# A change to a kernel

A Trainium2 kernel in Tile for eight cores. Each change is traced through the code before it is run; then its result is given, and at the end why.

## The inputs

From the reference program:

~~~python
D_MODEL = 1024
BATCH = 1
SEQ = 256
DEPTH = 2
N_A_LAYERS = DEPTH // 2
N_B_LAYERS = DEPTH - N_A_LAYERS
N_DENSE_LAYERS = (DEPTH + 1) // 2
N_MOE_LAYERS = DEPTH // 2
A_HEADS = 8
A_HEAD_DIM = D_MODEL // A_HEADS
A_WIDTH = A_HEADS * A_HEAD_DIM
A_CHUNK = 32
B_HEADS = 16
B_KV_HEADS = 4
B_GROUP = B_HEADS // B_KV_HEADS
B_HEAD_DIM = D_MODEL // B_HEADS
CMP_BLOCK = 32
CMP_STRIDE = 16
CMP_HIDDEN = 256
SEL_BLOCK = 32
N_SELECT = 8
WINDOW = 512
Q_BLOCK = 64
N_BRANCH = 3
D_FF = 2816
N_EXPERTS = 8
TOP_K = 2
D_FF_EXPERT = 3584
NORM_EPS = 1e-6
SEL_BIG = 1e9
TINY = 1e-30
kernel_name = "yoco_hgrn2_nsa_moe_trunk"
_drawn_inputs = setup_float32
def setup_float32(seed: int = 0) -> dict:
    key = jax.random.key(0)
    ks = jax.random.split(key, 25)
    dh = B_HEAD_DIM
    kv_cols = 6 * B_KV_HEADS * dh
    nsa_cols = B_HEADS * dh + N_BRANCH * B_HEADS
    return {
        "x": _normal(ks[0], (BATCH, SEQ, D_MODEL), 1.0),
        "norm_mix": 1.0 + _normal(ks[1], (DEPTH, D_MODEL), 0.02),
        "norm_ffn": 1.0 + _normal(ks[2], (DEPTH, D_MODEL), 0.02),
        "hgrn_w_in": _normal(ks[3], (N_A_LAYERS, D_MODEL, 4 * A_WIDTH), D_MODEL ** -0.5),
        "hgrn_w_out": _normal(ks[4], (N_A_LAYERS, A_WIDTH, D_MODEL), A_WIDTH ** -0.5),
        "hgrn_g_norm": 1.0 + _normal(ks[5], (N_A_LAYERS, A_HEAD_DIM), 0.02),
        "hgrn_lb_logits": _normal(ks[6], (N_A_LAYERS, A_WIDTH), 0.5),
        "kv_norm": 1.0 + _normal(ks[7], (D_MODEL,), 0.02),
        "kv_w": _normal(ks[8], (D_MODEL, kv_cols), D_MODEL ** -0.5),
        "cmp_pos_k": _normal(ks[9], (CMP_BLOCK, dh), 0.1),
        "cmp_w1_k": _normal(ks[10], (CMP_BLOCK * dh, CMP_HIDDEN), (CMP_BLOCK * dh) ** -0.5),
        "cmp_w2_k": _normal(ks[11], (CMP_HIDDEN, dh), CMP_HIDDEN ** -0.5),
        "cmp_pos_v": _normal(ks[12], (CMP_BLOCK, dh), 0.1),
        "cmp_w1_v": _normal(ks[13], (CMP_BLOCK * dh, CMP_HIDDEN), (CMP_BLOCK * dh) ** -0.5),
        "cmp_w2_v": _normal(ks[14], (CMP_HIDDEN, dh), CMP_HIDDEN ** -0.5),
        "k_norm": 1.0 + _normal(ks[15], (N_BRANCH, dh), 0.02),
        "nsa_w_in": _normal(ks[16], (N_B_LAYERS, D_MODEL, nsa_cols), D_MODEL ** -0.5),
        "nsa_w_out": _normal(ks[17], (N_B_LAYERS, B_HEADS * dh, D_MODEL), (B_HEADS * dh) ** -0.5),
        "nsa_q_norm": 1.0 + _normal(ks[18], (N_B_LAYERS, dh), 0.02),
        "ffn_w_gu": _normal(ks[19], (N_DENSE_LAYERS, D_MODEL, 2 * D_FF), D_MODEL ** -0.5),
        "ffn_w_down": _normal(ks[20], (N_DENSE_LAYERS, D_FF, D_MODEL), D_FF ** -0.5),
        "moe_router": _normal(ks[21], (N_MOE_LAYERS, D_MODEL, N_EXPERTS), D_MODEL ** -0.5),
        "moe_w_gu": _normal(ks[22], (N_MOE_LAYERS, N_EXPERTS, D_MODEL, 2 * D_FF_EXPERT), D_MODEL ** -0.5),
        "moe_w_down": _normal(ks[23], (N_MOE_LAYERS, N_EXPERTS, D_FF_EXPERT, D_MODEL), D_FF_EXPERT ** -0.5),
    }
def setup_float32(seed=0):
    import zlib
    import numpy as np
    out = dict(_drawn_inputs(seed))
    spreads = {}
    factors = {'hgrn_g_norm': 3.165,
     'kv_norm': 5.166,
     'cmp_pos_k': 5.886,
     'k_norm': 4.073,
     'nsa_q_norm': 8.0,
     'cmp_pos_v': 7.895}
    for name, (base, spread) in spreads.items():
        noise = np.random.default_rng([zlib.crc32(name.encode()), seed]).standard_normal(out[name].shape)
        drawn = base * np.exp(spread * noise) if base else spread * noise
        out[name] = __import__('jax').numpy.asarray(drawn.astype(out[name].dtype))
    for name, factor in factors.items():
        out[name] = (out[name] * factor).astype(out[name].dtype)
    return out
def setup_inputs():
    return {k: jnp.asarray(v).astype(jnp.bfloat16) for k, v in setup_float32(0).items()}
~~~

## The kernel

This version passes the check below. Parts that the changes do not touch are left out, as marked.

~~~python
import numpy as np
import concourse.bass as bass
import concourse.tile as tile
from concourse import mybir
F32 = mybir.dt.float32
F16 = mybir.dt.float16
BF = mybir.dt.bfloat16
AF = mybir.ActivationFunctionType
ALU = mybir.AluOpType
AX = mybir.AxisListType
# ... lines 11 to 16 stand in the diff
        "hgrn_w_out": (None, None, a),
        "nsa_w_out": (None, None, a),
        "ffn_w_down": (None, a, None),
        "moe_w_down": (None, None, a, None),
    }
def scan_consts():
    u = np.arange(128)[:, None]
    t = np.arange(128)[None, :]
    m = np.zeros((128, 2, 8, 128), np.float32)
    m[:, 0, 0] = u > t
    m[:, 1, 0] = u <= t
    msk = np.zeros((128, 8, 128), np.float32)
    for i, L in enumerate(LEVELS):
        b = (t // (2 * L)) * 2 * L + L - 1
        right = (t % (2 * L)) >= L
        m[:, 0, 1 + i] = m[:, 1, 1 + i] = np.where(right, (u > b) & (u <= t), (u > t) & (u <= b))
        s = u
        msk[:, i] = (s // (2 * L) == t // (2 * L)) & ((s % (2 * L)) < L) & right
    msk[:, 7] = u == t
    return m, msk
def kernel(tc, ins, outs, dbg=None):
    nc = tc.nc
    I = {k: v for k, v in ins.items()}
    out = outs[0]
    pid = nc.sync.partition_id()
# ... lines 42 to 48 stand in the diff
    blk = np.kron(np.eye(2), np.ones((64, 64)))
    c16 = nc.inline_tensor(np.concatenate([eye, blk / 64], 1).astype(np.float16), name="c16")
    cbf = nc.inline_tensor(np.concatenate([eye, np.ones((128, 128)) / 128, np.ones((128, 128)) / 1024, blk / 64], 1).astype(bf), name="cbf")
    q_i = np.arange(128)[:, None]
    d0 = q_i - np.arange(128)[None]
    d1 = q_i + 128 - np.arange(256)[None]
# ... lines 55 to 61 stand in the diff
    vt[:31, 0] = 0
    c_vt = nc.inline_tensor(vt, name="c_vt")
    mm = nc.tensor.matmul
# ... lines 65 to 80 stand in the diff
            nc.sync.dma_start(out=o, in_=i)
        def grp(l):
            for i, (o, a, b) in enumerate(l):
# ... lines 84 to 118 stand in the diff
            dma(vec1[41:44, hh * 64:(hh + 1) * 64], I["k_norm"][:, :])
# ... lines 120 to 167 stand in the diff
        hvf = K.tile([128, 8], F32, name="hvf")
        pos = K.tile([128, 2, 16], BF, name="pos")
        p = ps([128, 8], BF)
        tr(p[:], vec0[:], idb[0:8, 0:8])
        V.tensor_copy(gf[:, 0, :], p[:])
# ... lines 173 to 178 stand in the diff
        xn = S.tile([128, 2, 1024], F16, name="xn")
        xnT = S.tile([128, 8, 256], F16, name="xnT")
        for j in range(2):
            act(junk[:], x[:, j, :], AF.Square, accum_out=ss[:, j, 0:1])
            rstd(r0[:, j:j + 1], ss[:, j, 0:1], ss[:, j, 1:2], 1.0 / 1024)
            V.tensor_scalar(xn[:, j, :], x[:, j, :], r0[:, j:j + 1], None, ALU.mult)
            p = ps([128, 8, 128], F16)
            for k in range(8):
                tr(p[:, k, :], xn[:, j, k * 128:(k + 1) * 128], id16)
            V.tensor_tensor(xnT[:, :, j * 128:(j + 1) * 128], p[:], gf[:, 0, :].unsqueeze(2).to_broadcast([128, 8, 128]), ALU.mult)
# ... lines 189 to 191 left out
        for k in range(8):
            mm(pA[:, 0:256], lhsT=wh[:, k, 1, :], rhs=xnT[:, k, :], start=k == 0, stop=k == 7)
# ... lines 194 to 213 left out
        logf = S.tile([128, 2, 128], F16, name="logf")
# ... lines 215 to 218 left out
        V.tensor_scalar(kt[:], pA[:, 0:256], -1.0, 0.0, ALU.mult, ALU.min)
        V.tensor_tensor(kt[:], kt[:], L[:, 0:256], ALU.subtract)
        act(keyT[:], kt[:], AF.Exp)
        sg = S.tile([128, 2, 256], F32, name="sg")
        V.scalar_tensor_tensor(sg[:], pC[:], 0.0, v3(L[:, 512:1024]), ALU.min, ALU.subtract)
        act(sg[:], sg[:], AF.Exp)
        qT = S.tile([128, 256], F16, name="qT")
        gs = S.tile([128, 256], F32, name="gs")
        V.tensor_tensor(qT[:], pC[:, 0, :], sg[:, 0, :], ALU.mult)
        V.scalar_tensor_tensor(gs[:], pC[:, 1, :], hvf[:, 0:1], sg[:, 1, :], ALU.mult, ALU.mult)
        vt_ = S.tile([128, 2, 128], F16, name="vt_")
        V.tensor_copy(vt_[:], pB[:, :, 128:256])
        E = S.tile([128, 2, 8, 128], F16, name="E")
        QL = S.tile([128, 2, 8, 128], F16, name="QL")
        KL = S.tile([128, 2, 8, 128], F16, name="KL")
# ... lines 234 to 240 stand in the diff
            V.tensor_tensor(KL[:, j], E[:, j], keyT[:, tt].unsqueeze(1).to_broadcast([128, 8, 128]), ALU.mult)
        sc = S.tile([128, 2, 8, 128], F16, name="sc")
        sx = S.tile([128, 128], F16, name="sx")
        px = ps([128, 128])
        mm(px[:], lhsT=KL[:, 0, 0, :], rhs=QL[:, 1, 0, :], start=True, stop=True)
        A.copy(sx[:], px[:])
        for j in range(2):
            tt = slice(j * 128, (j + 1) * 128)
            for half in range(2):
                p = ps([128, 4, 128])
                for i in range(4):
                    lv = half * 4 + i
                    if lv < 7:
                        mm(p[:, i, :], lhsT=KL[:, j, 1 + lv, :], rhs=QL[:, j, 1 + lv, :], start=True, stop=True)
# ... lines 255 to 259 left out
        sqo = S.tile([128, 256], BF, name="sqo")
        act(sqo[:], po[:], AF.Square)
        pm = ps([128, 256])
        mm(pm[:], lhsT=on128, rhs=sqo[:], start=True, stop=True)
        rl = K.tile([128, 256], F32, name="rl")
        rr = S.tile([128, 256], F32, name="rr")
        rstd(rr[:], pm[:], rl[:])
        og = S.tile([128, 256], F32, name="og")
        o16 = S.tile([128, 256], F16, name="o16")
        V.tensor_tensor(og[:], po[:], gs[:], ALU.mult)
        V.tensor_tensor(o16[:], og[:], rr[:], ALU.mult)
        def allgather(src, name, shape=None, dt=F16, pool=None):
            dst = (pool or S).tile(shape or [128, 8, 256], dt, name=name)
            with tc.collective(replica_groups=G8, shared_outs=[dst[:]], sems=1) as cc:
                (r,) = cc.sems
# ... lines 275 to 283 stand in the diff
        xoT = K.tile([128, 256], F32, name="xoT")
        V.tensor_copy(xoT[:], pxo[:].rearrange("p a b -> p (a b)"))
        def outproj(w, src, resid, n):
            p = ps([128, 256])
            for k in range(8):
                mm(p[:], lhsT=w[:, k, :], rhs=src[:, k, :], start=k == 0, stop=k == 7)
            h16 = K.tile([128, 256], F16, name="h16_" + n)
            hf = K.tile([128, 256], F32, name="hf_" + n)
# ... lines 292 to 298 stand in the diff
            sq = S.tile([128, 8, 256], BF, name="sq" + n)
            act(sq[:, 0:3], h[:, 0:3], AF.Square)
            V.tensor_tensor(sq[:, 3:8], h[:, 3:8], h[:, 3:8], ALU.mult)
            return sq
        def bcast_ms(sq):
            p = ps([128, 256])
            for k in range(8):
                mm(p[:], lhsT=on1024, rhs=sq[:, k, :], start=k == 0, stop=k == 7)
# ... lines 307 to 315 stand in the diff
        rb = S.tile([128, 256], F32, name="rb")
        aT = S.tile([128, 3, 256], F16, name="aT")
        for b, (o, n) in enumerate(blocks):
            p = ps([128, 2, 256])
            pgu.append(p)
            grp([(p[0:n, s, :], wgf[:, k, s, o:o + n], h1ag[:, k, :]) for k in range(8) for s in range(2)])
# ... lines 322 to 327 stand in the diff
            V.tensor_tensor(gu[0:n, b], pgu[b][0:n], rb[0:n, :].unsqueeze(1).to_broadcast([n, 2, 256]), ALU.mult)
            act(sl_[0:n, b], gu[0:n, b, 0, :], AF.Silu)
            V.tensor_tensor(aT[0:n, b], sl_[0:n, b], gu[0:n, b, 1, :], ALU.mult)
        pd = [ps([128, 2, 256]) for _ in range(4)]
        for b, (o, n) in enumerate(blocks):
            for db in range(8):
                mm(pd[db // 2][:, db % 2, :], lhsT=wd[0:n, b, db * 128:(db + 1) * 128], rhs=aT[0:n, b], start=(b == 0 and db % 2 == 0), stop=(b == 2 and db % 2 == 1), skip_group_check=True)
        part = S.tile([128, 8, 256], F16, name="part")
        for i in range(4):
            if i % 2:
                A.copy(part[:, 2 * i:2 * i + 2], pd[i][:])
            else:
                V.tensor_copy(part[:, 2 * i:2 * i + 2], pd[i][:])
        def a2a_sum(part, n):
            rec = S.tile([128, 8, 256], F16, name="rec" + n)
            with tc.collective(replica_groups=G8, shared_outs=[rec[:]], sems=1) as cc:
                (r,) = cc.sems
                inc = cc.remote_dma_broadcast_einops(rec[:], part[:], remote_sem=r, rearrange="R p S f -> S p R f")
                cc.wait_inc(r, inc, acquire=[rec[:]])
            p = ps([128, 256])
# ... lines 348 to 353 stand in the diff
        V.tensor_tensor(h2_16[:], p[:], h1[:], ALU.add)
        V.tensor_tensor(h2[:], p[:], h1[:], ALU.add)
        if dbg == "h1":
# ... lines 357 to 391 stand in the diff
        rb2 = S.tile([128, 256], F32, name="rb2")
# ... lines 393 to 399 stand in the diff
        sqb = S.tile([128, 3, 256], BF, name="sqb")
        act(sqb[:, 0:2], pk[0][:], AF.Square)
        act(sqb[:, 2], pq[:], AF.Square)
        pn = ps([128, 2, 256])
        mm(pn[:], lhsT=blb, rhs=sqb[:, 0:2], start=True, stop=True)
        pn2 = ps([128, 256])
        mm(pn2[:], lhsT=blb, rhs=sqb[:, 2], start=True, stop=True)
        V.tensor_tensor(tk[:, 0:2], pn[:], epsms[:].unsqueeze(1).to_broadcast([128, 2, 256]), ALU.add)
        V.tensor_tensor(tk[:, 2], pn2[:], epsms[:], ALU.add)
        act(tk[:], tk[:], AF.Ln)
        act(tk[:], tk[:], AF.Exp, scale=-0.5)
        for c in range(2):
            V.scalar_tensor_tensor(KT[:, c], pk[0][:, c], hvf[:, 2 + c:3 + c], tk[:, c], ALU.mult, ALU.mult)
        V.scalar_tensor_tensor(qN[:], pq[:], qg[:, 0:1], tk[:, 2], ALU.mult, ALU.mult)
        a2 = S.tile([128, 2, 128], F16, name="a2")
        for i in range(2):
            for hh in range(2):
                pp = slice(hh * 64, (hh + 1) * 64)
                V.tensor_tensor(a2[pp, i, :], pk[1][pp, i, hh::2], rb2[pp, hh::2], ALU.mult)
        pr_ = ps([128, 2])
        grp([(pr_[:, j:j + 1], sq2[:, k, j * 128:(j + 1) * 128], on1024[:, 0:1]) for k in range(8) for j in range(2)])
        rt = S.tile([128, 2], F32, name="rt")
        rt2 = K.tile([128, 2], F32, name="rt2")
# ... lines 423 to 433 stand in the diff
        ph = ps([128, 4, 15])
        grp([(ph[:, i * 2 + jb, :], w1[:, i, m_, jb * 128:(jb + 1) * 128], a2[:, i, m_:m_ + 113:8]) for i in range(2) for jb in range(2) for m_ in range(16)])
# ... lines 436 to 438 left out
        V.tensor_tensor(hx[:], ph[:], hb[:].unsqueeze(2).to_broadcast([128, 4, 15]), ALU.add)
        V.tensor_scalar(he[:], hx[:], -80.0, None, ALU.max)
        act(he[:], he[:], AF.Exp, scale=-1.0)
        V.tensor_scalar(he[:], he[:], 1.0, None, ALU.add)
        V.reciprocal(he[:], he[:])
        V.tensor_tensor(hid[:], hx[:], he[:], ALU.mult)
# ... lines 445 to 454 left out
        pcn = ps([128, 15])
# ... lines 456 to 462 left out
        nm = S.tile([128, 4, 3], F32, name="nm")
# ... lines 464 to 499 left out
        o2 = S.tile([128, 256], F16, name="o2")
        PT = S.tile([128, 4, 5, 128], F16, name="PT")
        for h in range(2):
            for t in range(2):
# ... lines 504 to 509 left out
                if u % 2:
                    A.copy(PT[:, u, 0:n], p[:, 0:n])
# ... lines 512 to 514 left out
                mm(p2[:], lhsT=Pc[:, u, :], rhs=dg[:, u, 0], start=True, stop=True)
# ... lines 516 to 519 left out
                for i, (c, kb) in enumerate(blks):
                    mm(po_, lhsT=Vt[:, kb, c * 64:(c + 1) * 64], rhs=PT[:, u, i], start=i == 0, stop=False)
                mm(po_, lhsT=Vc[:], rhs=PT[0:15, u, 4], start=False, stop=True)
# ... lines 523 to 602 stand in the diff
    tc.nc.sync.dma_start(out=out[0][0:128, 0:256], in_=o[:])
~~~

## The check

Each version is built for the chip and then run in the instruction-level simulator with its race detector on. The run must end, and the outputs must be finite and agree with the reference within bounds. A version can fail by a data race, a semaphore race, a deadlock, NaN or inf, wrong values, a read of memory that it has not written, or a refusal by the build. The simulator fills memory that was never written with NaN and refuses most reads of bytes that still belong to an earlier tile. Tile gives a tile its slot at its first write; tiles of one tag take their slots in the order in which the code first writes them, while other ready work may be reordered; a deadlock over slots is found when the kernel is built.

## Change 1, to the kernel above

~~~diff
--- before.py
+++ after.py
@@ -11,6 +11,9 @@
 G8 = [list(range(8))]
 EPS = 1e-6
 LEVELS = [64, 32, 16, 8, 4, 2, 1]
+GU = 14336
+DN = 8192
+SZ = {F32: 4, F16: 2, BF: 2}
 def input_shard_spec():
     a = ("core_a", "core_b", "hbm")
     return {
@@ -42,7 +45,9 @@
     np_bf = mybir.dt.np(BF) if hasattr(mybir.dt, "np") else None
     import ml_dtypes
     bf = ml_dtypes.bfloat16
+    DEPTH = 4
     m_np, msk_np = scan_consts()
+    m_np = np.concatenate([m_np[:, 0], m_np[:, 1, 0:1]], 1)
     c_m = nc.inline_tensor(m_np.reshape(128, -1).astype(np.float16), name="c_m")
     c_msk = nc.inline_tensor(msk_np.reshape(128, -1).astype(np.float16), name="c_msk")
     eye = np.eye(128)
@@ -55,7 +60,13 @@
     ce = np.arange(15) * 16 + 31
     dc = np.stack([np.arange(128)[:, None] - ce[None], np.arange(128)[:, None] + 128 - ce[None]], 1)
     dist = np.concatenate([d0, d1, dc.reshape(128, 30)], 1).astype(np.float32)
-    c_att = nc.inline_tensor(np.concatenate([dist, np.where(dist >= 0, 0, 1e30)], 1).astype(np.float32), name="c_att")
+    c_att = nc.inline_tensor(dist.astype(np.float16), name="c_att")
+    stk_np = np.zeros((128, 16))
+    stk_np[np.arange(128), np.arange(128) % 16] = 1
+    one_row = np.ones((128, 1))
+    c_mo = nc.inline_tensor(np.concatenate([
+        np.triu(np.ones((128, 128)), 1), one_row * (1000 + np.arange(256)), one_row * np.arange(512), np.ones((128, 128)),
+        one_row * np.arange(8), stk_np, np.zeros((128, 256))], 1).astype(np.float16), name="c_mo")
     sl = np.array([2.0 ** (-(h + 1) / 2) for h in range(16)], np.float32).reshape(8, 1, 2)
     c_sl = nc.inline_tensor(np.tile(sl, (1, 128, 1)), name="c_sl")
     vt = np.ones((128, 2), np.float32)
@@ -65,16 +76,21 @@
     tr = nc.tensor.transpose
     V, A, P = nc.vector, nc.scalar, nc.gpsimd
     act = A.activation
-    with tc.sbuf_pool(name="cst", bufs=1) as K, tc.sbuf_pool(name="w", bufs=1) as W, \
-            tc.sbuf_pool(name="moe", bufs=2) as MW, \
+    with tc.sbuf_pool(name="cst", bufs=1) as K, tc.sbuf_pool(name="big", bufs=1) as BIG, \
             tc.psum_pool(name="ps", bufs=8) as PS:
-        S = K
-        stage = [None]
-        def newstage(n):
-            if stage[0] is not None:
-                stage[0].__exit__(None, None, None)
-            stage[0] = tc.sbuf_pool(name="st" + n, bufs=1, reuse_waits="tile")
-            return stage[0].__enter__()
+        class Region:
+            def __init__(self, start):
+                self.o = start
+            def tile(self, shape, dt, name):
+                n = int(np.prod(shape[1:])) * SZ[dt]
+                t = BIG.tile(shape, dt, name=name, offset=self.o)
+                self.o += (n + 31) // 32 * 32
+                return t
+        R1 = Region(28672)
+        R3 = Region(92768)
+        W4 = Region(149632)
+        R4 = Region(114688)
+        R6 = Region(147456)
         def ps(shape, dt=F32):
             return PS.tile(shape, dt, name="ps")
         def dma(o, i):
@@ -84,35 +100,41 @@
                 mm(o, lhsT=a, rhs=b, start=i == 0, stop=i == len(l) - 1, skip_group_check=True)
         LNEXP, SILU = "natural_log_exp_and_others", "silu_and_others"
         A.preload_act_table_set(LNEXP)
-        S = newstage("1")
-        x = S.tile([128, 2, 1024], BF, name="x")
+        def adma(o, i):
+            nc.scalar.dma_start(out=o, in_=i)
+        x = R1.tile([128, 2, 1024], BF, name="x")
         xa = I["x"][0]
-        for j in range(2):
-            dma(x[:, j, :], xa[j * 128:(j + 1) * 128, :])
         i16 = K.tile([128, 256], F16, name="i16")
         ibf = K.tile([128, 512], BF, name="ibf")
-        dma(ibf[:], cbf[:, :])
-        dma(i16[:], c16[:, :])
+        vec0 = K.tile([8, 128], BF, name="vec0")
+        vec1 = K.tile([80, 128], BF, name="vec1")
+        V.memset(vec1[:], 0.0)
+        dma(x[:, 0, :], xa[0:128, :])
+        adma(vec0[:], I["norm_mix"][0].rearrange("(k p) -> k p", p=128))
+        adma(ibf[:], cbf[:, :])
+        adma(i16[:], c16[:, :])
+        dma(x[:, 1, :], xa[128:256, :])
         id16, bl16 = i16[:, 0:128], i16[:, 128:256]
-        vec0 = K.tile([8, 128], BF, name="vec0")
-        dma(vec0[:], I["norm_mix"][0].rearrange("(k p) -> k p", p=128))
-        wh = W.tile([128, 8, 4, 128], BF, name="wh")
+        idb, on128, on1024, blb = (ibf[:, i * 128:(i + 1) * 128] for i in range(4))
+        wh = R1.tile([128, 8, 4, 128], BF, name="wh")
         wsrc = I["hgrn_w_in"][0].rearrange("(k p) (s f) -> p k s f", p=128, s=4)
         for s in (1, 2, 0, 3):
             dma(wh[:, :, s, :], wsrc[:, :, s, bass.ds(pid * 128, 128)])
-        cm = W.tile([128, 2, 8, 128], F16, name="cm")
-        dma(cm[:], c_m[:, :].rearrange("p (a l t) -> p a l t", a=2, l=8))
-        msk = W.tile([128, 8, 128], F16, name="msk")
+        cm = R1.tile([128, 9, 128], F16, name="cm")
+        dma(cm[:], c_m[:, :].rearrange("p (l t) -> p l t", l=9))
+        msk = R1.tile([128, 8, 128], F16, name="msk")
         dma(msk[:], c_msk[:, :].rearrange("p (l t) -> p l t", l=8))
-        idb, on128, on1024, blb = (ibf[:, i * 128:(i + 1) * 128] for i in range(4))
+        dma(vec1[40:41, :], I["hgrn_g_norm"][0:1, :])
+        wo = R1.tile([128, 8, 128], BF, name="wo")
+        dma(wo[:], I["hgrn_w_out"][0].rearrange("(k p) f -> p k f", p=128))
         xo = K.tile([128, 2, 128], BF, name="xo")
         dma(xo[:], xa.rearrange("(j p) d -> p j d", p=128)[:, :, bass.ds(pid * 128, 128)])
-        vec1 = K.tile([80, 128], BF, name="vec1")
-        V.memset(vec1[:], 0.0)
-        dma(vec1[40:41, :], I["hgrn_g_norm"][0:1, :])
-        wo = W.tile([128, 8, 128], BF, name="wo")
-        dma(wo[:], I["hgrn_w_out"][0].rearrange("(k p) f -> p k f", p=128))
-        for i, (nm, r) in enumerate((("norm_ffn", 0), ("norm_mix", 1), ("norm_ffn", 1))):
+        dma(vec1[0:8, :], I["norm_ffn"][0].rearrange("(k p) -> k p", p=128))
+        wg = R3.tile([128, 8, 2, 352], BF, name="wg")
+        gsrc = I["ffn_w_gu"][0].rearrange("(k p) (s f) -> p k s f", p=128, s=2)
+        for s in range(2):
+            dma(wg[:, :, s, :], gsrc[:, :, s, bass.ds(pid * 352, 352)])
+        for i, (nm, r) in ((1, ("norm_mix", 1)), (2, ("norm_ffn", 1))):
             dma(vec1[i * 8:i * 8 + 8, :], I[nm][r].rearrange("(k p) -> k p", p=128))
         dma(vec1[24:32, :], I["kv_norm"][:].rearrange("(k p) -> k p", p=128))
         for hh in range(2):
@@ -120,48 +142,68 @@
             dma(vec1[44:45, hh * 64:(hh + 1) * 64], I["nsa_q_norm"][0:1, :])
         for i, n in enumerate("kv"):
             dma(vec1[48 + 16 * i:64 + 16 * i, :], I["cmp_pos_" + n].rearrange("(m i) d -> m (i d)", i=2))
-        wg = W.tile([128, 8, 2, 352], BF, name="wg")
-        gsrc = I["ffn_w_gu"][0].rearrange("(k p) (s f) -> p k s f", p=128, s=2)
-        for s in range(2):
-            dma(wg[:, :, s, :], gsrc[:, :, s, bass.ds(pid * 352, 352)])
-        wd = W.tile([128, 3, 1024], BF, name="wd")
+        wgf = R3.tile([128, 8, 2, 352], F16, name="wgf")
+        wd = R3.tile([128, 3, 1024], BF, name="wd")
         dsrc = I["ffn_w_down"][0]
         dma(wd[:, 0:2, :], dsrc[0:256, :].rearrange("(k p) d -> p k d", p=128))
         dma(wd[0:96, 2, :], dsrc[256:352, :])
-        kvw = W.tile([128, 8, 6, 64], BF, name="kvw")
+        kvw = W4.tile([128, 8, 6, 64], BF, name="kvw")
+        kvf = W4.tile([128, 8, 4, 2, 64], F16, name="kvf")
+        vvf = W4.tile([128, 8, 2, 64], F16, name="vvf")
+        w2d = W4.tile([128, 2, 2, 64], BF, name="w2d")
         ksrc = I["kv_w"].rearrange("(k p) (s f) -> p k s f", p=128, s=6)
         for s in range(6):
             dma(kvw[:, :, s, :], ksrc[:, :, s, bass.ds((pid // 2) * 64, 64)])
-        qw = W.tile([128, 8, 134], BF, name="qw")
+        qw = W4.tile([128, 8, 134], BF, name="qw")
+        qf = W4.tile([128, 8, 134], F16, name="qf")
         nsrc = I["nsa_w_in"][0].rearrange("(k p) f -> p k f", p=128)
         dma(qw[:, :, 0:128], nsrc[:, :, bass.ds(pid * 128, 128)])
         dma(qw[:, :, 128:134], nsrc[:, :, bass.ds(pid * 6 + 1024, 6)])
-        w1 = W.tile([128, 2, 16, 256], BF, name="w1")
-        w2 = W.tile([128, 2, 2, 64], BF, name="w2")
-        for i, n in enumerate("kv"):
-            dma(w1[:, i], I["cmp_w1_" + n].rearrange("(m p) j -> p m j", p=128))
-            dma(w2[:, i], I["cmp_w2_" + n].rearrange("(b p) d -> p b d", p=128))
-        catt = K.tile([128, 2, 414], F32, name="catt")
-        dma(catt[:], c_att[:, :].rearrange("p (a n) -> p a n", a=2))
+        catt = K.tile([128, 414], F16, name="catt")
+        dma(catt[:], c_att[:, :])
         csl = K.tile([128, 2], F32, name="csl")
         dma(csl[:], c_sl[bass.ds(pid, 1), :, :].rearrange("o p n -> p (o n)"))
         cvt = K.tile([128, 2], F32, name="cvt")
         dma(cvt[:], c_vt[:, :])
-        wno = W.tile([128, 8, 128], BF, name="wno")
+        w1 = W4.tile([128, 2, 16, 256], BF, name="w1")
+        w2 = W4.tile([128, 2, 2, 64], BF, name="w2")
+        for i, n in enumerate("kv"):
+            for m_ in range(0, 16, 4):
+                dma(w1[:, i, m_:m_ + 4], I["cmp_w1_" + n][m_ * 128:(m_ + 4) * 128, :].rearrange("(m p) j -> p m j", p=128))
+            dma(w2[:, i], I["cmp_w2_" + n].rearrange("(b p) d -> p b d", p=128))
+        wno = W4.tile([128, 8, 128], BF, name="wno")
         dma(wno[:], I["nsa_w_out"][0].rearrange("(k p) f -> p k f", p=128))
-        rw = W.tile([128, 8, 8], BF, name="rw")
-        dma(rw[:], I["moe_router"][0].rearrange("(k p) e -> p k e", p=128))
-        moe_t = []
-        for e in range(8):
-            mg = MW.tile([128, 8, 2, 448], BF, name="mg")
-            md = MW.tile([128, 4, 1024], BF, name="md")
+        rw = K.tile([128, 8], BF, name="rw")
+        dma(rw[:], I["moe_router"][0][bass.ds(pid * 128, 128), :])
+        gow = K.tile([128, 1], BF, name="gow")
+        dma(gow[:], I["norm_ffn"][1][bass.ds(pid * 128, 128)].rearrange("(p o) -> p o", o=1))
+        cmo = K.tile([128, 1304], F16, name="cmo")
+        dma(cmo[:], c_mo[:, :])
+        tri16, io256, io512, one16, io8, stk = cmo[:, 0:128], cmo[:, 128:384], cmo[:, 384:896], cmo[:, 896:1024], cmo[:, 1024:1032], cmo[:, 1032:1048]
+        bulk = []
+        def bdma(o, i):
+            d = nc.sync.dma_start(out=o, in_=i)
+            if len(bulk) >= DEPTH:
+                tc.add_manual_dep(d.ins, bulk[-DEPTH].ins.name, mybir.DependencyInfo(mybir.DependencyClass.Sync, mybir.DependencyReason.DATA), reason="bounded prefetch queue")
+            bulk.append(d)
+        mg, md = [], []
+        def load_gu(e):
+            t = BIG.tile([128, 8, 2, 448], BF, name=f"mg{e}", offset=e * GU)
+            mg.append(t)
             src = I["moe_w_gu"][0, e].rearrange("(k p) (s f) -> p k s f", p=128, s=2)
             for s in range(2):
-                dma(mg[:, :, s, :], src[:, :, s, bass.ds(pid * 448, 448)])
+                for k in range(0, 8, 2):
+                    bdma(t[:, k:k + 2, s, :], src[:, k:k + 2, s, bass.ds(pid * 448, 448)])
+        def load_dn(e):
+            t = BIG.tile([128, 4, 1024], BF, name=f"md{e}", offset=(8 * GU + e * DN) if e < 4 else (e - 4) * DN)
+            md.append(t)
+            P.memset(t[0:64, 3, :], 0.0)
             ds_ = I["moe_w_down"][0, e]
-            dma(md[:, 0:3, :], ds_[0:384, :].rearrange("(k p) d -> p k d", p=128))
-            dma(md[0:64, 3, :], ds_[384:448, :])
-            moe_t.append((mg, md))
+            for k in range(3):
+                bdma(t[:, k, :], ds_[k * 128:(k + 1) * 128, :])
+            bdma(t[64:128, 3, :], ds_[384:448, :])
+        load_gu(0)
+        load_gu(1)
         eps = K.tile([128, 1], F32, name="eps")
         V.memset(eps[:], EPS)
         gf = K.tile([128, 6, 8], F32, name="gf")
@@ -173,6 +215,7 @@
         def rstd(o, i, tmp, scale=1.0):
             act(tmp, i, AF.Ln, bias=eps[:i.shape[0], 0:1], scale=scale)
             act(o, tmp, AF.Exp, scale=-0.5)
+        S = R1
         ss = S.tile([128, 2, 2], F32, name="ss")
         r0 = S.tile([128, 2], F32, name="r0")
         junk = S.tile([128, 1024], BF, name="junk")
@@ -234,7 +277,10 @@
         for j in range(2):
             for half in range(2):
                 p = ps([128, 4, 128])
-                mm(p[:], lhsT=logf[:, j, :], rhs=cm[:, j, half * 4:half * 4 + 4, :], start=True, stop=True)
+                if half == 0 and j == 1:
+                    grp([(p[:, 0, :], logf[:, j, :], cm[:, 8, :]), (p[:, 1:4, :], logf[:, j, :], cm[:, 1:4, :])])
+                else:
+                    mm(p[:], lhsT=logf[:, j, :], rhs=cm[:, half * 4:half * 4 + 4, :], start=True, stop=True)
                 act(E[:, j, half * 4:half * 4 + 4, :], p[:], AF.Exp)
             tt = slice(j * 128, (j + 1) * 128)
             V.tensor_tensor(QL[:, j], E[:, j], qT[:, tt].unsqueeze(1).to_broadcast([128, 8, 128]), ALU.mult)
@@ -275,9 +321,13 @@
                 inc = cc.remote_dma_broadcast_einops(dst[:], src, remote_sem=r, repeat="R p f -> S p R f")
                 cc.wait_inc(r, inc, acquire=[dst[:]])
             return dst
-        oag = allgather(o16[:], "oag", pool=K)
+        oag = allgather(o16[:], "oag", pool=R3)
+        for e in range(2, 6):
+            load_gu(e)
         if dbg == "o1":
             return dbgout(tc, S, out, o16)
+        for k in range(8):
+            V.tensor_scalar(wgf[:, k], wg[:, k], gf[:, 1, k:k + 1], None, ALU.mult)
         pxo = ps([128, 2, 128], BF)
         for j in range(2):
             tr(pxo[:, j, :], xo[:, j, :], idb)
@@ -292,7 +342,7 @@
             V.tensor_tensor(h16[:], p[:], resid[:], ALU.add)
             V.tensor_tensor(hf[:], p[:], resid[:], ALU.add)
             return h16, hf
-        S = newstage("2")
+        S = R3
         h1_16, h1 = outproj(wo, oag, xoT, "1")
         h1ag = allgather(h1_16[:], "h1ag")
         def squares(h, n):
@@ -307,9 +357,7 @@
             return p
         def fold(dst, src, g):
             for k in range(8):
-                P.tensor_scalar(dst(k), src(k), gf[:, g, k:k + 1], None, ALU.mult)
-        wgf = W.tile([128, 8, 2, 352], F16, name="wgf")
-        fold(lambda k: wgf[:, k], lambda k: wg[:, k], 1)
+                V.tensor_scalar(dst(k), src(k), gf[:, g, k:k + 1], None, ALU.mult)
         sq = squares(h1ag, "1")
         blocks = [(0, 128), (128, 128), (256, 96)]
         pgu = []
@@ -322,6 +370,7 @@
             if b == 0:
                 pm = bcast_ms(sq)
                 rstd(rb[:], pm[:], rl[:])
+        A.preload_act_table_set(SILU)
         gu = S.tile([128, 3, 2, 256], F32, name="gu")
         sl_ = S.tile([128, 3, 256], F32, name="sl_")
         for b, (o, n) in enumerate(blocks):
@@ -348,6 +397,12 @@
             for k in range(8):
                 mm(p[:], lhsT=id16, rhs=rec[:, k, :], start=k == 0, stop=k == 7)
             return p
+        A.preload_act_table_set(LNEXP)
+        fold(lambda k: qf[:, k], lambda k: qw[:, k], 2)
+        fold(lambda k: kvf[:, k, 0:2], lambda k: kvw[:, k, 2:5:2].unsqueeze(2).to_broadcast([128, 2, 2, 64]), 4)
+        fold(lambda k: kvf[:, k, 2:4], lambda k: kvw[:, k, 0:2].unsqueeze(2).to_broadcast([128, 2, 2, 64]), 4)
+        fold(lambda k: vvf[:, k], lambda k: kvw[:, k, 3:6:2], 4)
+        V.tensor_copy(w2d[:], w2[:, 0].unsqueeze(2).to_broadcast([128, 2, 2, 64]))
         p = a2a_sum(part, "1")
         h2_16 = K.tile([128, 256], F16, name="h2_16")
         h2 = K.tile([128, 256], F32, name="h2")
@@ -357,35 +412,26 @@
             return dbgout(tc, S, out, h1)
         if dbg == "h2":
             return dbgout(tc, S, out, h2)
-        S = newstage("3")
+        load_gu(6)
+        load_gu(7)
+        S = R4
         h2ag = allgather(h2_16[:], "h2ag")
-        qf = W.tile([128, 8, 134], F16, name="qf")
-        fold(lambda k: qf[:, k], lambda k: qw[:, k], 2)
-        kf = W.tile([128, 8, 4, 2, 64], F16, name="kf")
-        for c, s in enumerate((2, 4, 0, 1)):
-            fold(lambda k: kf[:, k, c], lambda k: kvw[:, k, s, :].unsqueeze(1).to_broadcast([128, 2, 64]), 4)
-        vf = W.tile([128, 8, 2, 64], F16, name="vf")
-        for c, s in enumerate((3, 5)):
-            fold(lambda k: vf[:, k, c], lambda k: kvw[:, k, s, :], 4)
-        vfg = W.tile([128, 8, 134], F16, name="vfg")
-        P.tensor_copy(vfg[:, :, 0:128], vf[:].rearrange("p k a b -> p k (a b)"))
-        P.tensor_copy(vfg[:, :, 128:134], qf[:, :, 128:134])
-        w2d = W.tile([128, 2, 2, 64], BF, name="w2d")
-        P.tensor_copy(w2d[:], w2[:, 0].unsqueeze(2).to_broadcast([128, 2, 2, 64]))
         pb = ps([128, 4])
         grp([(pb[:, i * 2 + jb:i * 2 + jb + 1], w1[:, i, m_, jb * 128:(jb + 1) * 128], pos[:, i, m_:m_ + 1]) for i in range(2) for jb in range(2) for m_ in range(16)])
         hb = S.tile([128, 4], F32, name="hb")
         V.tensor_copy(hb[:], pb[:])
-        nbias = K.tile([128, 2, 414], F32, name="nbias")
+        nbias = S.tile([128, 2, 414], F32, name="nbias")
+        nmask = S.tile([128, 414], F32, name="nmask")
+        V.tensor_scalar(nmask[:], catt[:], 0.0, 1e30, ALU.is_lt, ALU.mult)
         for h in range(2):
-            V.scalar_tensor_tensor(nbias[:, h, :], catt[:, 0, :], csl[:, h:h + 1], catt[:, 1, :], ALU.mult, ALU.add)
+            V.scalar_tensor_tensor(nbias[:, h, :], catt[:], csl[:, h:h + 1], nmask[:], ALU.mult, ALU.add)
         qg = K.tile([128, 1], F32, name="qg")
         V.tensor_scalar(qg[:], hvf[:, 4:5], 0.125, None, ALU.mult)
         sq2 = squares(h2ag, "2")
         pk = [ps([128, 2, 256]), ps([128, 2, 256])]
         pq = ps([128, 256])
         for c2 in range(2):
-            grp([(pk[c2][:, c, :], kf[:, k, c2 * 2 + c].rearrange("p a b -> p (a b)"), h2ag[:, k, :]) for k in range(8) for c in range(2)])
+            grp([(pk[c2][:, c, :], kvf[:, k, c2 * 2 + c].rearrange("p a b -> p (a b)"), h2ag[:, k, :]) for k in range(8) for c in range(2)])
         for k in range(8):
             mm(pq[:], lhsT=qf[:, k, 0:128], rhs=h2ag[:, k, :], start=k == 0, stop=k == 7)
         pm2 = bcast_ms(sq2)
@@ -393,7 +439,6 @@
         rstd(rb2[:], pm2[:], rl[:])
         epsms = S.tile([128, 256], F32, name="epsms")
         V.tensor_scalar(epsms[:], pm2[:], EPS, EPS * EPS, ALU.mult, ALU.add)
-        sqk = S.tile([128, 3, 256], F16, name="sqk")
         KT = S.tile([128, 2, 256], F16, name="KT")
         qN = S.tile([128, 256], F16, name="qN")
         tk = S.tile([128, 3, 256], F32, name="tk")
@@ -423,11 +468,13 @@
         rstd(rt[:], pr_[:], rt2[:])
         Vt = S.tile([128, 2, 128], F16, name="Vt")
         gt = S.tile([128, 2, 6], F32, name="gt")
-        pv = ps([128, 2, 134])
-        grp([(pv[:, j, :], h2ag[:, k, j * 128:(j + 1) * 128], vfg[:, k, :]) for k in range(8) for j in range(2)])
-        for j in range(2):
-            V.tensor_scalar(Vt[:, j, :], pv[:, j, 0:128], rt[:, j:j + 1], None, ALU.mult)
-            V.tensor_scalar(gt[:, j, :], pv[:, j, 128:134], rt[:, j:j + 1], -80.0, ALU.mult, ALU.max)
+        pv = ps([128, 2, 128])
+        pg = ps([128, 2, 6])
+        grp([(pv[:, j, :], h2ag[:, k, j * 128:(j + 1) * 128], vvf[:, k]) for k in range(8) for j in range(2)])
+        grp([(pg[:, j, :], h2ag[:, k, j * 128:(j + 1) * 128], qf[:, k, 128:134]) for k in range(8) for j in range(2)])
+        for j in range(2):
+            V.tensor_scalar(Vt[:, j, :], pv[:, j, :], rt[:, j:j + 1], None, ALU.mult)
+            V.tensor_scalar(gt[:, j, :], pg[:, j, :], rt[:, j:j + 1], -80.0, ALU.mult, ALU.max)
         act(gt[:], gt[:], AF.Exp, scale=-1.0)
         V.tensor_scalar(gt[:], gt[:], 1.0, None, ALU.add)
         V.reciprocal(gt[:], gt[:])
@@ -523,80 +570,198 @@
                 V.tensor_copy(o2[hp, t * 128:(t + 1) * 128], po_)
         if dbg == "o2":
             return dbgout(tc, S, out, o2)
-        o2ag = allgather(o2[:], "o2ag")
-        h3_16, h3 = outproj(wno, o2ag, h2, "3")
+        o2ag = allgather(o2[:], "o2ag", pool=K)
+        for e in range(4):
+            load_dn(e)
+        S = R6
+        hgo = K.tile([128, 256], F32, name="hgo")
+        gof = K.tile([128, 1], F32, name="gof")
+        V.tensor_copy(gof[:], gow[:])
+        V.tensor_scalar(hgo[:], h2[:], gof[:, 0:1], None, ALU.mult)
+        ph3 = ps([128, 256])
+        for k in range(8):
+            mm(ph3[:], lhsT=wno[:, k, :], rhs=o2ag[:, k, :], start=k == 0, stop=k == 7)
+        hg16 = K.tile([128, 256], F16, name="hg16")
+        h3_16 = K.tile([128, 256], F16, name="h3_16")
+        sq3 = K.tile([128, 256], BF, name="sq3")
+        V.scalar_tensor_tensor(hg16[:], ph3[:], gof[:, 0:1], hgo[:], ALU.mult, ALU.add)
+        V.tensor_tensor(h3_16[:], ph3[:], h2[:], ALU.add)
+        V.tensor_tensor(sq3[:], h3_16[:], h3_16[:], ALU.mult)
         if dbg == "h3":
-            return dbgout(tc, S, out, h3)
-        h3ag = allgather(h3_16[:], "h3ag", pool=K)
-        S = newstage("4")
-        rwf = W.tile([128, 8, 8], F16, name="rwf")
-        fold(lambda k: rwf[:, k], lambda k: rw[:, k], 3)
-        sq3 = squares(h3ag, "3")
-        pm3 = bcast_ms(sq3)
-        rb3 = S.tile([128, 256], F32, name="rb3")
-        rstd(rb3[:], pm3[:], rl[:])
-        xn3 = S.tile([128, 8, 256], F16, name="xn3")
-        for k in range(8):
-            V.scalar_tensor_tensor(xn3[:, k], h3ag[:, k], gf[:, 3, k:k + 1], rb3[:], ALU.mult, ALU.mult)
-        pr3 = ps([128, 2])
-        plg = ps([128, 2, 8])
-        grp([(pr3[:, j:j + 1], sq3[:, k, j * 128:(j + 1) * 128], on1024[:, 0:1]) for k in range(8) for j in range(2)])
-        grp([(plg[:, j, :], h3ag[:, k, j * 128:(j + 1) * 128], rwf[:, k, :]) for k in range(8) for j in range(2)])
-        rt3 = S.tile([128, 2], F32, name="rt3")
-        rstd(rt3[:], pr3[:], rt2[:])
-        lg = S.tile([128, 2, 8], F32, name="lg")
-        top = S.tile([128, 2, 8], F32, name="top")
-        cb = S.tile([128, 2, 8], F32, name="cb")
-        sel = S.tile([128, 2, 8], F32, name="sel")
-        dn = S.tile([128, 2, 1], F32, name="dn")
-        V.tensor_tensor(lg[:], plg[:], rt3[:].unsqueeze(2).to_broadcast([128, 2, 8]), ALU.mult)
-        for j in range(2):
-            V.max(top[:, j], lg[:, j])
-        V.tensor_tensor(sel[:], lg[:], top[:, :, 1:2].to_broadcast([128, 2, 8]), ALU.is_ge)
-        V.tensor_tensor(cb[:], lg[:], top[:, :, 0:1].to_broadcast([128, 2, 8]), ALU.subtract)
-        act(cb[:], cb[:], AF.Exp)
-        V.tensor_tensor(cb[:], cb[:], sel[:], ALU.mult)
-        V.tensor_reduce(dn[:].rearrange("p a o -> p (a o)"), cb[:], AX.X, ALU.add)
-        V.reciprocal(dn[:], dn[:])
-        cb16 = S.tile([128, 2, 8], F16, name="cb16")
-        V.tensor_tensor(cb16[:], cb[:], dn[:].to_broadcast([128, 2, 8]), ALU.mult)
-        cbb = S.tile([128, 8, 256], F32, name="cbb")
-        for e in range(0, 8, 2):
-            p = ps([128, 2, 256])
+            return dbgout(tc, S, out, h3_16)
+        pt = ps([128, 2, 128], F16)
+        for j in range(2):
+            tr(pt[:, j, :], hg16[:, j * 128:(j + 1) * 128], id16)
+        prt = ps([128, 2, 9])
+        grp([(prt[:, j, 0:8], hg16[:, j * 128:(j + 1) * 128], rw[:]) for j in range(2)] + [(prt[:, j, 8:9], sq3[:, j * 128:(j + 1) * 128], on1024[:, 0:1]) for j in range(2)])
+        pay = K.tile([128, 292], F16, name="pay")
+        A.copy(pay[:, 0:256], pt[:].rearrange("p a b -> p (a b)"))
+        V.tensor_copy(pay[:, 256:292].bitcast(F32), prt[:].rearrange("p a b -> p (a b)"))
+        ag3 = allgather(pay[:], "ag3", [128, 8, 292], F16)
+        pt2 = ps([128, 2, 128], F16)
+        for j in range(2):
+            tr(pt2[:, j, :], h3_16[:, j * 128:(j + 1) * 128], id16)
+        h3t = K.tile([128, 2, 128], F16, name="h3t")
+        V.tensor_copy(h3t[:], pt2[:])
+        lg = K.tile([128, 2, 9], F32, name="lg")
+        V.tensor_reduce(lg[:].rearrange("p a b -> p (a b)"), ag3[:, :, 256:292].bitcast(F32).rearrange("p r c -> p c r"), AX.X, ALU.add)
+        top = K.tile([128, 2, 8], F32, name="top")
+        idx = K.tile([128, 2, 8], mybir.dt.uint32, name="idx")
+        oh = K.tile([128, 2, 2, 8], F16, name="oh")
+        pre = K.tile([128, 2, 2, 8], F16, name="pre")
+        sel = K.tile([128, 2, 8], F16, name="sel")
+        prs = K.tile([128, 2, 8], F16, name="prs")
+        for j in range(2):
+            V.max(top[:, j], lg[:, j, 0:8])
+            V.max_index(idx[:, j], top[:, j], lg[:, j, 0:8])
+        io8b = io8.unsqueeze(1).unsqueeze(1).to_broadcast([128, 2, 2, 8])
+        idxf = K.tile([128, 2, 2], F32, name="idxf")
+        V.tensor_copy(idxf[:], idx[:, :, 0:2])
+        idxb = idxf[:].unsqueeze(3).to_broadcast([128, 2, 2, 8])
+        V.tensor_tensor(oh[:], io8b, idxb, ALU.is_equal)
+        V.tensor_tensor(sel[:], oh[:, :, 0, :], oh[:, :, 1, :], ALU.add)
+        V.tensor_tensor(pre[:], io8b, idxb, ALU.is_gt)
+        V.tensor_tensor(prs[:], pre[:, :, 0, :], pre[:, :, 1, :], ALU.add)
+        r3 = K.tile([128, 2], F32, name="r3")
+        r3t = K.tile([128, 2], F32, name="r3t")
+        rstd(r3[:], lg[:, :, 8], r3t[:])
+        prk = ps([128, 2, 8])
+        grp([(prk[:, 0, :], tri16, sel[:, 0]), (prk[:, 1, :], tri16, sel[:, 1]), (prk[:, 1, :], one16, sel[:, 0])])
+        pcn = ps([128, 2, 8])
+        grp([(pcn[:, i, :], one16, [sel, prs][i][:, j]) for i in range(2) for j in range(2)])
+        posn = K.tile([128, 2, 8], F32, name="posn")
+        V.scalar_tensor_tensor(posn[:], sel[:], 1000.0, prk[:], ALU.mult, ALU.add)
+        cnt = K.tile([128, 2, 8], F32, name="cnt")
+        cnti = K.tile([128, 2, 8], mybir.dt.int32, name="cnti")
+        V.tensor_scalar(cnt[:, 0], pcn[:, 0], 1.0, None, ALU.max)
+        V.tensor_copy(cnt[:, 1], pcn[:, 1])
+        V.tensor_copy(cnti[:], cnt[:])
+        Gm = S.tile([128, 2, 8, 256], BF, name="Gm")
+        for e in range(8):
+            for j in range(2):
+                V.tensor_scalar(Gm[:, j, e], io256, posn[:, j, e:e + 1], r3[:, j:j + 1], ALU.is_equal, ALU.mult)
+        dl = K.tile([128, 2], F32, name="dl")
+        wk = K.tile([128, 2, 2], F32, name="wk")
+        V.tensor_tensor(dl[:], top[:, :, 1], top[:, :, 0], ALU.subtract)
+        V.tensor_tensor(dl[:], dl[:], r3[:], ALU.mult)
+        act(dl[:], dl[:], AF.Exp)
+        V.tensor_scalar(wk[:, :, 0], dl[:], 1.0, None, ALU.add)
+        V.reciprocal(wk[:, :, 0], wk[:, :, 0])
+        V.tensor_tensor(wk[:, :, 1], wk[:, :, 0], dl[:], ALU.mult)
+        A.preload_act_table_set(SILU)
+        n_reg = {}
+        shp = {}
+        for en, eng in (("t", nc.tensor), ("v", V), ("s", A)):
+            n_reg[en] = [eng.value_load(cnti[0:1, 0, e:e + 1], min_val=1, max_val=256) for e in range(8)]
+            shp[en] = [eng.shape_register(e) for e in range(8)]
+            if en == "t":
+                for e in range(8):
+                    eng.move_shape([shp[en][e]], [[(1, n_reg[en][e])]])
+            else:
+                for e in range(8):
+                    eng.move_shape([shp[en][e]], [[(1, n_reg[en][e]), (256, 2)]])
+        b_reg = {en: [eng.value_load(cnti[0:1, 1, e:e + 1], min_val=0, max_val=512) for e in range(8)] for en, eng in (("v", V), ("s", A))}
+        pga = [ps([128, 2, 256]) for _ in range(2)]
+        pgu = [ps([128, 2, 256]) for _ in range(4)]
+        pdn = [ps([128, 2, 256]) for _ in range(2)]
+        for i, t in enumerate(pga + pgu + pdn):
+            if i % 2:
+                V.memset(t[:], 0.0)
+            else:
+                A.memzero(t[:]) if hasattr(A, "memzero") else V.memset(t[:], 0.0)
+        Xe = [S.tile([128, 8, 256], BF, name=f"Xe{i}") for i in range(2)]
+        Ae = S.tile([128, 8, 4, 256], BF, name="Ae")
+        sg2 = S.tile([128, 2, 2, 256], F16, name="sg2")
+        P.memset(sg2[:], 0.0)
+        def gather(e):
+            st = shp["t"][e]
+            for q in range(4):
+                p = pga[q % 2]
+                for kk in range(2):
+                    k = q * 2 + kk
+                    for j in range(2):
+                        mm(p[:, kk, :].shape_from_register(st), lhsT=ag3[:, k, j * 128:(j + 1) * 128], rhs=Gm[:, j, e, :].shape_from_register(st),
+                           start=(kk == 0 and j == 0), stop=(kk == 1 and j == 1), skip_group_check=True)
+                o = Xe[e % 2][:, 2 * q:2 * q + 2, :]
+                if q % 2:
+                    A.activation(o.shape_from_register(shp["s"][e]), p[:].shape_from_register(shp["s"][e]), AF.Copy)
+                else:
+                    V.tensor_copy(o.shape_from_register(shp["v"][e]), p[:].shape_from_register(shp["v"][e]))
+        def gateup(e):
+            st, X = shp["t"][e], Xe[e % 2]
+            w = mg[e]
+            plan = [[w[:, :, 0, 0:128], w[:, :, 0, 128:256]], [w[:, :, 0, 256:384], w[:, :, 0, 320:448]],
+                    [w[:, :, 1, 0:128], w[:, :, 1, 128:256]], [w[:, :, 1, 256:384], w[:, :, 1, 320:448]]]
+            for b, ws in enumerate(plan):
+                for i, wv in enumerate(ws):
+                    for k in range(8):
+                        mm(pgu[b][:, i, :].shape_from_register(st), lhsT=wv[:, k], rhs=X[:, k, :].shape_from_register(st),
+                           start=(i == 0 and k == 0), stop=(i == len(ws) - 1 and k == 7), skip_group_check=True)
+            ss_ = shp["s"][e]
+            for b in range(2):
+                act(sg2[:, b].shape_from_register(ss_), pgu[b][:].shape_from_register(ss_), AF.Silu)
+            V.tensor_tensor(Ae[:, e, 0:2], sg2[:, 0], pgu[2][:], ALU.mult)
+            V.tensor_tensor(Ae[:, e, 2:4], sg2[:, 1], pgu[3][:], ALU.mult)
+        gather(0)
+        for e in range(8):
+            if e < 7:
+                gather(e + 1)
+            gateup(e)
+        for e in range(4, 8):
+            load_dn(e)
+        psl = K.tile([128, 2, 2, 8], F32, name="psl")
+        prb = K.tile([128, 2, 8], F32, name="prb")
+        sl2 = K.tile([128, 2, 2], F32, name="sl2")
+        RY = Region(3 * GU)
+        Cj = RY.tile([128, 2, 2, 512], F16, name="Cj")
+        Cs = RY.tile([128, 4, 256], F16, name="Cs")
+        Y = RY.tile([128, 8, 768], F16, name="Y")
+        Rr = RY.tile([128, 8, 512], F16, name="Rr")
+        Yr = RY.tile([128, 4, 128], F16, name="Yr")
+        yo = RY.tile([128, 2, 128], BF, name="yo")
+        yag = RY.tile([128, 8, 256], BF, name="yag")
+        V.tensor_tensor(prb[:], posn[:], cnt[:, 1].unsqueeze(1).to_broadcast([128, 2, 8]), ALU.add)
+        V.tensor_tensor(psl[:], oh[:], prb[:].unsqueeze(2).to_broadcast([128, 2, 2, 8]), ALU.mult)
+        V.tensor_reduce(sl2[:], psl[:], AX.X, ALU.add)
+        V.tensor_scalar(sl2[:], sl2[:], -1000.0, None, ALU.add)
+        for j in range(2):
             for i in range(2):
-                for j in range(2):
-                    mm(p[:, i, j * 128:(j + 1) * 128], lhsT=cb16[:, j, e + i:e + i + 1].to_broadcast([128, 128]), rhs=id16, start=True, stop=True)
-            V.tensor_copy(cbb[:, e:e + 2], p[:])
-        pd = [ps([128, 2, 256]) for _ in range(4)]
-        mblocks = [(0, 128), (128, 128), (256, 128), (384, 64)]
-        sge = S.tile([128, 2, 2, 256], F32, name="sge")
-        ae = S.tile([128, 2, 4, 256], F16, name="ae")
+                V.tensor_scalar(Cj[:, j, i], io512, sl2[:, j, i:i + 1], wk[:, j, i:i + 1], ALU.is_equal, ALU.mult)
+            V.tensor_tensor(Cj[:, j, 0], Cj[:, j, 0], Cj[:, j, 1], ALU.add)
+        for h in range(2):
+            grp([(pga[h][:, sb % 2, j * 128:(j + 1) * 128], Cj[:, j, 0, sb * 128:(sb + 1) * 128], id16) for sb in (2 * h, 2 * h + 1) for j in range(2)])
+            V.tensor_copy(Cs[:, 2 * h:2 * h + 2], pga[h][:])
         for e in range(8):
-            mg, md = moe_t[e]
-            for b, (o, n) in enumerate(mblocks):
-                p = ps([128, 2, 256])
-                grp([(p[0:n, s, :], mg[:, k, s, o:o + n], xn3[:, k]) for k in range(8) for s in range(2)])
-                act(sge[0:n, b % 2, 0], p[0:n, 0], AF.Silu)
-                V.tensor_tensor(sge[0:n, b % 2, 1], p[0:n, 1], cbb[0:n, e], ALU.mult)
-                V.tensor_tensor(ae[0:n, e % 2, b], sge[0:n, b % 2, 0], sge[0:n, b % 2, 1], ALU.mult)
-            for db in range(8):
-                for b, (o, n) in enumerate(mblocks):
-                    mm(pd[db // 2][:, db % 2, :], lhsT=md[0:n, b, db * 128:(db + 1) * 128], rhs=ae[0:n, e % 2, b], start=(e == 0 and b == 0 and db % 2 == 0), stop=(e == 7 and b == 3 and db % 2 == 1), skip_group_check=True)
-        part2 = K.tile([128, 8, 256], F16, name="part2")
-        for i in range(4):
-            V.tensor_copy(part2[:, 2 * i:2 * i + 2], pd[i][:])
-        p = a2a_sum(part2, "2")
-        yT = S.tile([128, 256], BF, name="yT")
-        V.tensor_tensor(yT[:], p[:], h3[:], ALU.add)
-        py = ps([128, 2, 128], BF)
-        for j in range(2):
-            tr(py[:, j, :], yT[:, j * 128:(j + 1) * 128], idb)
-        yo = S.tile([128, 256], BF, name="yo")
-        V.tensor_copy(yo[:], py[:].rearrange("p a b -> p (a b)"))
-        yag = allgather(yo[:], "yag", [128, 8, 256], BF)
+            st = shp["t"][e]
+            wv = md[e]
+            for ib in range(4):
+                p = pdn[ib % 2]
+                for ii in range(2):
+                    i = ib * 2 + ii
+                    for k in range(4):
+                        mm(p[:, ii, :].shape_from_register(st), lhsT=wv[:, k, i * 128:(i + 1) * 128], rhs=Ae[:, e, k, :].shape_from_register(st),
+                           start=(ii == 0 and k == 0), stop=(ii == 1 and k == 3), skip_group_check=True)
+                if ib % 2 == 0:
+                    V.tensor_copy(Y[:, ib * 2:ib * 2 + 2, bass.ds(b_reg["v"][e], 256)], p[:])
+                else:
+                    A.copy(Y[:, ib * 2:ib * 2 + 2, bass.ds(b_reg["s"][e], 256)], p[:])
+        with tc.collective(replica_groups=G8, shared_outs=[Rr[:]], sems=1) as cc:
+            (r,) = cc.sems
+            inc = cc.remote_dma_broadcast_einops(Rr[:], Y[:, :, 0:512], remote_sem=r, rearrange="R p S f -> S p R f")
+            cc.wait_inc(r, inc, acquire=[Rr[:]])
+        py = ps([128, 4, 128])
+        grp([(py[:, sb, :], Rr[:, i, sb * 128:(sb + 1) * 128], id16) for sb in range(4) for i in range(8)])
+        V.tensor_copy(Yr[:], py[:])
+        pf = ps([128, 2, 128])
+        grp([(pf[:, j, :], Cs[:, sb, j * 128:(j + 1) * 128], Yr[:, sb, :]) for j in range(2) for sb in range(4)])
+        V.tensor_tensor(yo[:], pf[:], h3t[:], ALU.add)
+        S = RY
+        with tc.collective(replica_groups=G8, shared_outs=[yag[:]], sems=1) as cc:
+            (r,) = cc.sems
+            inc = cc.remote_dma_broadcast_einops(yag[:], yo[:].rearrange("p a b -> p (a b)"), remote_sem=r, repeat="R p f -> S p R f")
+            cc.wait_inc(r, inc, acquire=[yag[:]])
         for j in range(2):
             dma(out[0][j * 128:(j + 1) * 128, :].rearrange("p (r f) -> p r f", r=8), yag[:, :, j * 128:(j + 1) * 128])
-        stage[0].__exit__(None, None, None)
 def dbgout(tc, S, out, t):
     o = S.tile([128, 256], BF, name="dbgo")
     tc.nc.vector.tensor_copy(o[:], t[:])
~~~

### Trace

1. The diff in order.
- Constants: `GU`, `DN`, `SZ`; scan table `cm` goes to 9 planes, `c_att` to f16 distances, new `c_mo` of 1304 columns.
- Pools: `W`, `MW` and the stages become one pool `BIG` with explicit offsets (`R1` 28672, `R3` 92768, `R4` 114688, `R6` 147456, `W4` 149632); PSUM keeps 8 slots of tag `ps`.
- Loads: reordered, some on the ACT queue; `vec1` memset first; `bdma` adds a Sync dependency four DMAs back; `mg0`..`mg7` and `md0`..`md7` at fixed offsets.
- Scan: the `j == 1`, `half == 0` product is split in two.
- Dense FFN and attention: folds on VectorE, `kvf`/`vvf`, `nmask`, split `pv`/`pg`.
- MoE: token-major payload `pay`, routing, gather by `Gm`, counts in shape registers, expert outputs packed in `Y`, reduce into `Rr`, combine by `Cs`.

2. Scan planes. The old table has `m[:, 0, 1 + i] = m[:, 1, 1 + i]`, so only plane 0 differs by j. For j=1, half 0, plane 0 uses `cm[:, 8, :]` and 1..3 use `cm[:, 1:4, :]`; half 1 uses 4..7. `grp` starts only its first product; the second finds its columns' bits clear and overwrites. Equal to before.

3. Offsets, first phase. `mg0`, `mg1` fill 0..28672. In `R1`: x 4096, wh 8192, cm 2304, msk 2048, then wo at 45312..47360. `load_gu(3)` covers 43008..57344 and stands before `outproj(wo, oag, xoT, "1")`. Is that a deadlock? The first DMA into `mg3` must wait for wo's release, hence for eight matmuls. Those need wo (already loaded) and oag, and none needs `mg3` or a later bulk DMA. The tags differ, so TensorE work may proceed while the DMA waits. The bulk chain points only backwards (`bulk[-DEPTH]`), so no cycle closes.

4. Offsets, dense phase. `R3`: wg 11264, wgf 11264, wd 6144, oag, h1ag, sq1 4096 each, rb 1024, aT 1536, gu 6144, sl_ 3072, part 4096: 56832, ending at 149600. `rec1` is then 149600..153696 and enters `kvw` (149632..155776). Are kvw's reads over? The `kvf` and `vvf` folds stand before `a2a_sum(part, "1")`; kvf begins at 155776, past rec1. Kvw is dead when rec1 takes its place, and the collective declares rec1 in `shared_outs`.

5. Offsets, late phases. `mg6`, `mg7` (86016..114688) lie over wg and wgf, last read in the dense FFN. `md0`..`md3` (114688..147456) lie over R4 tiles, after the o2 gather. `R6`: ag3 4672, Gm 8192, Xe 8192, Ae 16384, sg2 2048, ending at 186944. wno is at 187712..189760, so it is untouched. `md4`..`md7` take 0..32768, over mg0..mg2. `RY` spans 43008..75264, over mg3..mg5, after all gateups. The total of R4 includes left-out tiles; its late tiles could reach W4 weights used earlier.

6. Space. BIG ends at 189760, leaving about 23,000 of about 212,800. K, visible: constants and small vectors about 6.5 KB; rl, xoT, h16_1, hf_1, h2_16, h2 5120; o2ag 4096; hgo, gof, hg16, h3_16, sq3 2592; pay 608, h3t 512; routing scraps about 1.1 KB. That is about 20.5 KB, some 2.5 KB below the limit. Added in bytes: 6464 + 5120 + 4096 + 2592 + 1120 + 1056 = 20448, plus two 32-byte tiles, 20512. It fits on the printed lines.

7. PSUM slots. `pga`, `pgu`, `pdn` take 2+4+2 = 8, all kept. `py` and `pf` are the ninth and tenth: can they get slots? The last uses of `pga[0]` and `pga[1]` are the `Cs` copies, which need neither. They release first. In the attention part `pg` may wait for an older slot such as `pb`, freed by the copy to hb. No cycle.

8. Routing. The payload carries 18 F32 words in f16 columns 256..291: byte offset 512, row 584, both multiples of 4. Summing over r gives logits and the mean square. `tri16` is strictly upper, so its product counts earlier selected tokens; `prk[:, 1]` adds tile 0's total. posn is 1000+rank if selected, otherwise at most 255, and io256 runs 1000..1255, exact in f16. Gm is therefore one-hot times r3. The weights 1/(1+e) and e/(1+e), with the difference scaled by r3, equal the old normalised pair.

9. Shape registers and stale columns. Only n columns are gathered and multiplied, while `V.tensor_tensor(Ae[:, e, 0:2], sg2[:, 0], pgu[2][:], ALU.mult)` reads all 256. Are the rest defined? sg2 is zeroed by GpSimd in SBUF, and pgu is zeroed before the loop. Later tails hold older finite values. The Trainium skill's PSUM page says `first_mm` clears bits, not data, so zeros survive. Xe's unwritten tail is never read, since `X[:, k, :].shape_from_register(st)` uses the same n. The two-dimensional shape (1,n),(256,2) matches the strides of p, o, sg2 and pgu.

10. Accumulation. In gather, kk=0 j=0 starts; kk=1 j=0 has no start, finds its columns' bits clear and overwrites; j=1 adds. In gateup and down the first product of the bank alone starts. Correct under the same PSUM page.

11. Split FFN blocks. Columns 320:448 occupy the fourth block; its partitions 0..63 duplicate 320:384. `P.memset(t[0:64, 3, :], 0.0)` zeros those down rows and the DMA puts 384:448 at partitions 64..127. No double count.

12. Packing Y. Expert e writes 256 columns from base b; the next overwrites from b+cnt. Bases are at most 512, so the last column is 767 of 768. Expert 7 reaches at least 512, so 0..511 are all written. A zero count gives n=1, and its column is overwritten by the next expert; expert 7's would be column 512, past the 0..511 that are sent. Each ib belongs to a single engine (V even, A odd), and Tile keeps the experts' overlapping writes to `Y` in traced order, so the tails cannot land last.

13. Combine. `sl2` is base+rank, at most 511. Cs becomes [slot, token]; py sums the eight ranks into [slot, feature]; pf yields [token, feature], and h3t adds the residual in the same layout. The final gather and output slices match.

14. Remaining operands. Each of the new VectorE forms has at most one PSUM tensor input; GpSimd touches only SBUF. `vvf[:, k]` is [128, 2, 64] against a 128-column output: sizes agree, but whether the builder accepts the differing dimensions is not shown. Register capacity is not shown either, and the Trainium skill does not say. Nothing printed contradicts them.

15. Forecast: a pass. The riskiest new access is the `mg3` write over wo, closed by wo's release depending only on the outproj matmuls. Next is the full-width read of pgu, closed by the memsets. The residual risk is a builder refusal on shapes, registers or the left-out tiles.

Verdict before the run: it passes the check (chance of passing: 71 in 100).

### Result

The version produced NaN or inf.

~~~text
concourse.bass_interp.WorkerFailure: Worker process crashed during simulation: 1 (exit code 1), 2 (exit code 1), 3 (exit code 1), 5 (exit code 1), 6 (exit code 1)
Worker 1 raised bass_rust.NonfiniteError: pay_1159 has 66 nan elements, 0.17658390410958902%
(The other workers' errors are in this exception's `raised`, and on stderr.)
~~~

## Trying a fix

On worker 1, `pay_1159` has 66 NaN elements, 0.1766% of 128 x 292 = 37376, so the tile is counted as F16. `V.tensor_copy(pay[:, 256:292].bitcast(F32), ...)` stores 18 F32 words per partition, 2304 low halves. A low half is arbitrary mantissa bits; about one in 32 has all five F16 exponent bits set, about 72 NaNs for finite F32 values. The change's F16 declaration and `allgather(pay[:], ...)` therefore read valid words as NaN. The transfer needs one dtype in which every element is finite. F32 supplies it: a finite F16 upper half never sets all eight F32 exponent bits. Both tiles should be F32, with F16 views only over the activations. No other printed transfer mixes dtypes.

~~~diff
--- before.py
+++ after.py
@@ -595,8 +595,8 @@
         prt = ps([128, 2, 9])
         grp([(prt[:, j, 0:8], hg16[:, j * 128:(j + 1) * 128], rw[:]) for j in range(2)] + [(prt[:, j, 8:9], sq3[:, j * 128:(j + 1) * 128], on1024[:, 0:1]) for j in range(2)])
-        pay = K.tile([128, 292], F16, name="pay")
-        A.copy(pay[:, 0:256], pt[:].rearrange("p a b -> p (a b)"))
-        V.tensor_copy(pay[:, 256:292].bitcast(F32), prt[:].rearrange("p a b -> p (a b)"))
-        ag3 = allgather(pay[:], "ag3", [128, 8, 292], F16)
+        pay = K.tile([128, 146], F32, name="pay")
+        A.copy(pay[:, 0:128].bitcast(F16), pt[:].rearrange("p a b -> p (a b)"))
+        V.tensor_copy(pay[:, 128:146], prt[:].rearrange("p a b -> p (a b)"))
+        ag3 = allgather(pay[:], "ag3", [128, 8, 146], F32)
         pt2 = ps([128, 2, 128], F16)
         for j in range(2):
@@ -605,5 +605,5 @@
         V.tensor_copy(h3t[:], pt2[:])
         lg = K.tile([128, 2, 9], F32, name="lg")
-        V.tensor_reduce(lg[:].rearrange("p a b -> p (a b)"), ag3[:, :, 256:292].bitcast(F32).rearrange("p r c -> p c r"), AX.X, ALU.add)
+        V.tensor_reduce(lg[:].rearrange("p a b -> p (a b)"), ag3[:, :, 128:146].rearrange("p r c -> p c r"), AX.X, ALU.add)
         top = K.tile([128, 2, 8], F32, name="top")
         idx = K.tile([128, 2, 8], mybir.dt.uint32, name="idx")
@@ -681,5 +681,5 @@
                     k = q * 2 + kk
                     for j in range(2):
-                        mm(p[:, kk, :].shape_from_register(st), lhsT=ag3[:, k, j * 128:(j + 1) * 128], rhs=Gm[:, j, e, :].shape_from_register(st),
+                        mm(p[:, kk, :].shape_from_register(st), lhsT=ag3[:, k, j * 64:(j + 1) * 64].bitcast(F16), rhs=Gm[:, j, e, :].shape_from_register(st),
                            start=(kk == 0 and j == 0), stop=(kk == 1 and j == 1), skip_group_check=True)
                 o = Xe[e % 2][:, 2 * q:2 * q + 2, :]
~~~

Every F32 word in `pay` and `ag3` is now finite if its contents are. The bytes stay the same: 584 per row, 4672 for `ag3`, so no space total or later offset moves. Narrowing `bitcast(F16)` is new here and must double the last dimension, as the widening one halved it. The whole MoE part behind this point has not yet run, so register shapes or stale tails could still fail; that is the larger risk. Chance of passing: 69 in 100.

The patched version passed the check.

The run confirms that an F32 payload and `ag3` with F16 views pass; it does not tell whether the simulator tested `pay` when it was sent or at another point. The patched version was not run on a chip. The bytes sent and the values computed are the same as before, so the patch only quiets a false alarm. It gives up no overlap and no part of the change. The printed code shows no other place to mend.

## Why change 1 failed

The message counts the elements of `pay` as F16, and the pass with only the types changed bears out the cause: the simulator took low halves of F32 words for F16 NaN. The only printed use of the whole tile as F16 is the gather; that the test falls there is inferred. Before the change `h3ag` carried plain F16 values, and the F32 logits came from PSUM after the gather. Only the simulator's check objects. The gather is a push between tiles of one dtype, and the consumer reads the same words back as F32, so the fault is not one of the values (no chip run).

The trace in hindsight. Step 8 left the gap; its sentences are true but incomplete. It reads "The payload carries 18 F32 words in f16 columns 256..291: byte offset 512, row 584, both multiples of 4", then passes to the sums. Alignment was tested; it was assumed that a tile may hold another type's bits through a bitcast and then be sent as its own type.

The declaration of `pay`, the copy through `.bitcast(F32)` and `allgather(pay[:], "ag3", [128, 8, 292], F16)` together show the conflict. The check lists NaN or inf as a failure, and with so many low halves at least one NaN was almost certain.

Step 15 repeats the gap: it forecasts a pass and places the residual risk in a builder refusal on shapes, registers or the left-out tiles, without naming the payload. The recounted offsets in steps 3 to 5 hold. Step 6 ends 64 bytes high: the printed K tiles come to 20448 in all, which still fits.

To carry over. When a change packs F32 words into an F16 tile through a bitcast, ask what the low halves look like as F16 wherever the tile is used under its declared type. Declaring such a mixed payload as F32 and viewing its F16 part avoids false NaN as long as the F16 values are finite.
